# A change to a kernel

A Trainium2 kernel in Tile for eight cores. Each change is traced through the code before it is run; then its result is given, and at the end why.

## The inputs

From the reference program:

~~~python
D_MODEL = 1024
BATCH = 1
SEQ = 2048
DEPTH = 2
HEAD_DIM = 64
ATTN_WIDTH = D_MODEL
N_Q_HEADS = ATTN_WIDTH // HEAD_DIM
N_KV_HEADS = N_Q_HEADS // 4
Q_PER_KV = N_Q_HEADS // N_KV_HEADS
KV_WIDTH = N_KV_HEADS * HEAD_DIM
WINDOW = 128
ATTN_BLOCK = 128
D_INNER = D_MODEL
SSM_HEAD_DIM = 64
N_SSM_HEADS = D_INNER // SSM_HEAD_DIM
N_SSM_GROUPS = 2
SSM_HEADS_PER_GROUP = N_SSM_HEADS // N_SSM_GROUPS
D_STATE = 128
CONV_WIDTH = 4
CHUNK = 128
CONV_CH = D_INNER + 2 * N_SSM_GROUPS * D_STATE
MIX_WIDTH = ATTN_WIDTH + D_INNER
IN_SPLITS = tuple(int(s) for s in np.cumsum([ATTN_WIDTH, KV_WIDTH, KV_WIDTH, ATTN_WIDTH, D_INNER, CONV_CH]))
IN_WIDTH = IN_SPLITS[-1] + N_SSM_HEADS
DEEPNORM_ALPHA = (2.0 * DEPTH) ** 0.25
DEEPNORM_BETA = (8.0 * DEPTH) ** -0.25
LN_EPS = 1e-5
RMS_EPS = 1e-5
kernel_name = "hybrid_swa_sink_ssd_deepnorm"
_drawn_inputs = setup_float32
def setup_float32(seed: int = 0) -> dict:
    key = jax.random.key(0)
    ks = jax.random.split(key, 12)
    f32 = jnp.float32
    x = jax.random.normal(ks[0], (BATCH, SEQ, D_MODEL), f32)
    w_in = jax.random.normal(ks[1], (DEPTH, D_MODEL, IN_WIDTH), f32) * D_MODEL ** -0.5
    conv_w = jax.random.normal(ks[2], (DEPTH, CONV_WIDTH, CONV_CH), f32) * CONV_WIDTH ** -0.5
    conv_b = jax.random.normal(ks[3], (DEPTH, CONV_CH), f32) * 0.02
    dt0 = jnp.exp(jax.random.uniform(ks[4], (DEPTH, N_SSM_HEADS), f32) * (jnp.log(0.1) - jnp.log(0.001)) + jnp.log(0.001))
    dt_bias = dt0 + jnp.log(-jnp.expm1(-dt0))
    a_log = jnp.log(jax.random.uniform(ks[5], (DEPTH, N_SSM_HEADS), f32, 1.0, 16.0))
    d_skip = 1.0 + 0.1 * jax.random.normal(ks[6], (DEPTH, N_SSM_HEADS), f32)
    ssm_norm_w = 1.0 + 0.02 * jax.random.normal(ks[7], (DEPTH, D_INNER), f32)
    sinks = jax.random.normal(ks[8], (DEPTH, N_Q_HEADS), f32)
    w_out = jax.random.normal(ks[9], (DEPTH, MIX_WIDTH, D_MODEL), f32) * (MIX_WIDTH ** -0.5 * DEEPNORM_BETA)
    ln_g = 1.0 + 0.02 * jax.random.normal(ks[10], (DEPTH, D_MODEL), f32)
    ln_b = 0.02 * jax.random.normal(ks[11], (DEPTH, D_MODEL), f32)
    return {"x": x, "w_in": w_in, "conv_w": conv_w, "conv_b": conv_b, "dt_bias": dt_bias,
            "a_log": a_log, "d_skip": d_skip, "ssm_norm_w": ssm_norm_w, "sinks": sinks,
            "w_out": w_out, "ln_g": ln_g, "ln_b": ln_b}
def setup_float32(seed=0):
    import zlib
    import numpy as np
    out = dict(_drawn_inputs(seed))
    spreads = {}
    factors = {'conv_b': 5.864, 'ssm_norm_w': 8.0, 'sinks': 67.087}
    for name, (base, spread) in spreads.items():
        noise = np.random.default_rng([zlib.crc32(name.encode()), seed]).standard_normal(out[name].shape)
        drawn = base * np.exp(spread * noise) if base else spread * noise
        out[name] = __import__('jax').numpy.asarray(drawn.astype(out[name].dtype))
    for name, factor in factors.items():
        out[name] = (out[name] * factor).astype(out[name].dtype)
    return out
def setup_inputs():
    return {k: jnp.asarray(v).astype(jnp.bfloat16) for k, v in setup_float32(0).items()}
~~~

## The kernel

This version passes the check below. Parts that the changes do not touch are left out, as marked.

~~~python
import numpy as np
import ml_dtypes
import concourse.bass as bass
import concourse.tile as tile
from concourse import mybir
F32 = mybir.dt.float32
BF16 = mybir.dt.bfloat16
U8 = mybir.dt.uint8
ALU = mybir.AluOpType
ACTF = mybir.ActivationFunctionType
# ... lines 11 to 17 stand in the diff
    p = np.arange(128)
    bf = ml_dtypes.bfloat16
    r, c = p[:, None], p[None, :]
    le = (r <= c).astype(np.float32)
    gt = (r > c).astype(np.float32)
    cbf = np.zeros((128, 512), bf)
# ... lines 24 to 28 left out
    cf = np.concatenate([((r - c) % 128).astype(np.float32), le, gt, np.ones((128, 128), np.float32)], 1)
# ... lines 30 to 37 left out
def kernel(tc, ins, outs):
    nc = tc.nc
    V, S, G, T, SY = nc.vector, nc.scalar, nc.gpsimd, nc.tensor, nc.sync
    cons = {k: nc.inline_tensor(v, name="c_" + k) for k, v in _constants().items()}
    x, w_in, w_out = ins["x"], ins["w_in"], ins["w_out"]
    out = outs[0]
# ... lines 44 to 50 stand in the diff
        psS = st.enter_context(tc.psum_pool(name="psS", bufs=1))
        ptp = st.enter_context(tc.psum_pool(name="ptp", bufs=2))
        pid_s = SY.partition_id()
        pid_g = G.partition_id()
        def mm_tile():
            return pmm.tile([128, 512], F32, name="mm", tag="mm")
        def tp_tile():
            return ptp.tile([128, 1024], BF16, name="tp", tag="tp")
        xtok = [lp.tile([128, 1024], BF16, name=f"xtok{b}", tag=f"xtok{b}") for b in range(2)]
        for b in range(2):
# ... lines 61 to 71 stand in the diff
        def load_next(parts=1):
            i = wnext[0]
            if i >= len(WCH):
                return
            wnext[0] += 1
            l, c0 = WCH[i]
            if c0 >= 0:
                t = wp.tile([128, 8, 512], BF16, name="w", tag="w")
                src = w_in[l, :, c0:c0 + 512].rearrange("(k p) c -> p k c", p=128)
                n = 8 // parts
                for q in range(parts):
                    SY.dma_start(out=t[:, q * n:(q + 1) * n, :], in_=src[:, q * n:(q + 1) * n, :])
            else:
                r0 = (-1 - c0) * 512
                t = wp.tile([128, 4, 1024], BF16, name="w", tag="w")
                SY.dma_start(out=t[:], in_=w_out[l, r0:r0 + 512, :].rearrange("(c p) m -> p c m", p=128))
            wtile[(l, c0)] = t
        load_next(4)
        core = cp.tile([128, 8], F32, name="core")
# ... lines 91 to 97 stand in the diff
        G.dma_start(out=vrA[0:96, :], in_=ins["conv_w"].rearrange("l k (c p) -> (l k c) p", p=128))
        b4 = cp.tile([128, 4, 32], BF16, name="b4")
        for i, nm in enumerate(("dt_bias", "a_log", "d_skip", "sinks")):
            G.dma_start(out=b4[:, i, :], in_=ins[nm].rearrange("l h -> (l h)").partition_broadcast(128))
# ... lines 102 to 158 stand in the diff
        V.tensor_scalar(cwb[:], tp[:, :96], 0.5, None, ALU.mult)
        def build_diag(l):
            d = lp.tile([128, 48, 128], BF16, name="diag", tag="diag")
            for t0, t1 in ((8, 12), (0, 8)):
                for k in range(4):
                    G.affine_select(out=d[:, k * 12 + t0:k * 12 + t1, :],
                                    in_=cwb[:, l * 48 + k * 12 + t0:l * 48 + k * 12 + t1].unsqueeze(2)
                                    .to_broadcast([128, t1 - t0, 128]),
# ... lines 167 to 173 stand in the diff
        bigrow = cp.tile([1, 256], BF16, name="bigrow")
        V.tensor_scalar(bigrow[:], ones[:], core[0:1, 4:5], None, ALU.mult)
        sel = cp.tile([24, 3], BF16, name="sel")
        V.tensor_copy(sel[:], core[0:24, 1:4])
        flag = core[:, 0:1]
        bf = cp.tile([128, 4, 2, 16], F32, name="bf")
# ... lines 180 to 182 left out
        V.tensor_scalar(ae[:], ae[:], -1.0, None, ALU.mult)
        nsink = cp.tile([128, 2, 16], F32, name="nsink")
        V.tensor_scalar(nsink[:], bf[:, 3], -1.0, None, ALU.mult)
        dcol = cp.tile([128, 2, 8], F32, name="dcol")
        for a in range(2):
            V.tensor_copy(dcol[64 * a:64 * a + 64], bf[64 * a:64 * a + 64, 2].rearrange(
# ... lines 189 to 203 stand in the diff
                t = lp.tile([128, 1024], BF16, name=tag, tag=tag)
                G.dma_start(out=t[:], in_=ins[nm][l].partition_broadcast(128))
# ... lines 206 to 215 stand in the diff
                            channel_multiplier=1)
            wdt = wdt2[:, l]
            pd = mm_tile()
            for b in range(2):
                for k in range(8):
                    T.matmul(pd[:, b * 16:b * 16 + 16], lhsT=xT[:, k, 4 + 128 * b:132 + 128 * b], rhs=wdt[:, k, :],
# ... lines 222 to 234 left out
            dAb = lp.tile([128, 2, 16], BF16, name="dAb", tag="dAb")
            V.tensor_copy(dAb[:], dA[:])
            pc = mm_tile()
            for i in range(3):
                T.matmul(pc[:, i * 32:(i + 1) * 32], lhsT=cf[:, 128 + i * 128:256 + i * 128],
                         rhs=dA[:].rearrange("p b h -> p (b h)"), start=True, stop=True)
            ex = lp.tile([128, 3, 2, 16], F32, name="ex", tag="ex")
            S.activation(ex[:].rearrange("p a b h -> p (a b h)"), pc[:, 0:96], ACTF.Exp)
# ... lines 243 to 263 stand in the diff
                    o = (c % 4) * 128
                    for k in range(8):
                        T.matmul(ps[:, :259], lhsT=wx[:, k, o:o + 128], rhs=xT[:, k, 1:260],
                                 start=k == 0, stop=k == 7)
                    xr = sp.tile([128, 260], BF16, name="xr", bufs=3)
                    S.copy(xr[:, 0:259], ps[:, :259])
                    pcv = mm_tile()
                    T.matmul(pcv[:, :256], lhsT=brow[0:1, l, c * 128:(c + 1) * 128], rhs=ones[:], start=True, stop=False)
                    for t in range(4):
                        T.matmul(pcv[:, :256], lhsT=diag[:, t * 12 + c, :], rhs=xr[:, t:t + 256],
                                 start=False, stop=t == 3)
                    th = sp.tile([128, 256], BF16, name="th", bufs=3)
                    S.activation(th[:], pcv[:, :256], ACTF.Tanh)
# ... lines 277 to 369 stand in the diff
                    ps = mm_tile()
                    for k in range(8):
                        T.matmul(ps[:, :256], lhsT=wq[:, k, g * 128:(g + 1) * 128],
# ... lines 373 to 381 stand in the diff
                        kv = 2 * kp + gp
                        pe = sp.tile([128, 4, 128], F32, name="pe", tag="f2", bufs=2)
                        P = sp.tile([128, 4, 128], BF16, name="P")
                        for s in range(2):
                            Sps = psS.tile([128, 2, 256], F32, name=f"S{s}", tag=f"S{s}")
                            pr = slice(64 * s, 64 * s + 64)
# ... lines 388 to 409 left out
                        tp = tp_tile()
                        for i in range(4):
                            T.transpose(tp[:, i * 128:(i + 1) * 128], P[:, i, :], ident)
                        tv = tp[:, 0:512].rearrange("p (i t) -> p i t", i=4)
# ... lines 414 to 419 left out
                        for s in range(2):
                            for gi in range(2):
                                i, j = 2 * s + gi, 4 * gp + 2 * gi + s
                                o = av[:, j * 64:(j + 1) * 64]
                                T.matmul(o, lhsT=po[:, i, :], rhs=vsb[:, b, kv * 64:(kv + 1) * 64],
                                         start=True, stop=False)
                                T.matmul(o, lhsT=pp[:, i, :], rhs=vprev, start=False, stop=True)
                    es = sp.tile([128, 8], F32, name="es")
                    V.tensor_tensor(es[:], bf[:, 3, l, 8 * kp:8 * kp + 8], mx[:], ALU.add)
                    S.activation(es[:], es[:], ACTF.Exp)
# ... lines 430 to 439 stand in the diff
                    ps = mm_tile()
                    for k in range(8):
                        T.matmul(ps[:, :256], lhsT=wz[:, k, g * 128:(g + 1) * 128],
                                 rhs=xT[:, k, 4:260], start=k == 0, stop=k == 7)
                    th = sp.tile([128, 256], BF16, name="th", bufs=3)
                    S.activation(th[:], ps[:, :256], ACTF.Tanh, scale=0.5)
                    V.scalar_tensor_tensor(gz[:, g, :], th[:], 1.0, ps[:, :256], ALU.add, ALU.mult)
                load_next()
                at = attT[kp]
                for b in (1, 0):
# ... lines 450 to 490 stand in the diff
                    t1 = sp.tile([128, 8, 64], BF16, name="t1", tag="b1", bufs=4)
                    V.tensor_tensor(t1[:], po_[:].rearrange("p (h d) -> p h d", h=8), bc8(ecs[:, c, hs]), ALU.mult)
                    py = mm_tile()
                    T.matmul(py[:], lhsT=ident, rhs=t1[:].rearrange("p h d -> p (h d)"), start=True, stop=False)
                    for k in range(4):
# ... lines 496 to 502 stand in the diff
                    S.activation(sq[:], gt[:, g, :], ACTF.Square, accum_out=ss[:, g:g + 1])
                V.tensor_scalar(ss[:], ss[:], 1.0 / 512, 4.0e-5, ALU.mult, ALU.add)
                rs = sp.tile([128, 2], F32, name="rs")
                G.tensor_tensor(rs[:], ss[:], neghalf[:], ALU.pow)
                gn = sp.tile([128, 1024], BF16, name="gn", tag="b2", bufs=3)
                for g in range(2):
                    V.scalar_tensor_tensor(gn[:, g * 512:(g + 1) * 512], gt[:, g, :], rs[:, g:g + 1],
                                           wnb[:, g * 512:(g + 1) * 512], ALU.mult, ALU.mult)
                tp = tp_tile()
                for k in range(8):
# ... lines 513 to 522 stand in the diff
                for n in range(2):
                    if (b == 0) == last:
                        ps = psS.tile([128, 512], F32, name=f"S{n}", tag=f"S{n}")
                    else:
                        ps = mm_tile()
# ... lines 528 to 538 left out
                V.bn_aggr(mv[:], bst[:].rearrange("p a b -> p (a b)"))
                rstd = sp.tile([128, 1], F32, name="rstd")
                V.tensor_scalar(rstd[:], mv[:, 1:2], 1.0e-5, None, ALU.add)
                G.tensor_tensor(rstd[:], rstd[:], neghalf[:, 0:1], ALU.pow)
                if not last:
# ... lines 544 to 553 stand in the diff
                    for k in range(8):
                        dst = xT_n[:, k, 4 + 128 * b:132 + 128 * b]
                        src = tp[:, k * 128:(k + 1) * 128]
                        if k % 2:
# ... lines 558 to 566 stand in the diff
                        ob = lp.tile([128, 512], BF16, name=f"ob{b}{n}", tag=f"ob{b}{n}")
# ... lines 568 to 581 stand in the diff
~~~

## The check

Each version is built for the chip and then run in the instruction-level simulator with its race detector on. The run must end, and the outputs must be finite and agree with the reference within bounds. A version can fail by a data race, a semaphore race, a deadlock, NaN or inf, wrong values, a read of memory that it has not written, or a refusal by the build. The simulator fills memory that was never written with NaN and refuses most reads of bytes that still belong to an earlier tile. Tile gives a tile its slot at its first write; tiles of one tag take their slots in the order in which the code first writes them, while other ready work may be reordered; a deadlock over slots is found when the kernel is built. The race detector takes semaphore waits and drains, with what follows from them, as order. Queue order serves between TensorE's matmuls and transposes, except in the row-tile case below; on another engine it does not order a compute instruction's write after an earlier compute instruction's read, whatever the distance. It also counts as data races, when nothing orders them, two engines on one PSUM bank and 32-partition quadrant, reads included; two matmuls from different row tiles of one tiling mode into one bank and quadrant; and two Pool instructions in which different Q7 cores both read or both write the same 16 partitions, the cores being counted from each operand's start partition. A wait on an engine's compute instruction covers its earlier compute instructions. Most reads of SBUF or PSUM bytes last written under another tensor's name are refused, padding included.

## Change 1, to the kernel above

~~~diff
--- before.py
+++ after.py
@@ -11,7 +11,7 @@
 AX = mybir.AxisListType
 GROUPS = [list(range(8))]
 ALPHA = (2.0 * 2) ** 0.25
-NEG = -1.0e30
+NBUF = 8
 def input_shard_spec():
     return {}
 def _constants():
@@ -44,7 +44,7 @@
     from contextlib import ExitStack
     with ExitStack() as st:
         cp = st.enter_context(tc.sbuf_pool(name="const", bufs=1))
-        wp = st.enter_context(tc.sbuf_pool(name="wts", bufs=7))
+        wp = st.enter_context(tc.sbuf_pool(name="wts", bufs=NBUF))
         lp = st.enter_context(tc.sbuf_pool(name="layer", bufs=1))
         sp = st.enter_context(tc.sbuf_pool(name="work", bufs=2))
         pmm = st.enter_context(tc.psum_pool(name="pmm", bufs=4))
@@ -61,11 +61,14 @@
             SY.dma_start(out=xtok[b][:], in_=x[0, bass.ds(pid_s * 256 + 128 * b, 128), :])
         cbf = cp.tile([128, 512], BF16, name="cbf")
         S.dma_start(out=cbf[:], in_=cons["cbf"][:, :])
+        cf = cp.tile([128, 512], F32, name="cf")
+        S.dma_start(out=cf[:], in_=cons["cf"][:, :])
+        dist = cf[:, 0:128]
         ident, le_b, gt_b = cbf[:, 0:128], cbf[:, 128:256], cbf[:, 256:384]
         mask_u8 = cbf[:, 384:512].bitcast(U8).rearrange("p (a t) -> p a t", a=2)
         WCH = []
         for l in range(2):
-            WCH += [(l, c) for c in (1024, 4608, 3584, 4096, 0, 512, 1536, 2048, 2560, 3072)]
+            WCH += [(l, c) for c in (1024, 0, 4608, 2560, 3072, 3584, 512, 4096, 1536, 2048)]
             WCH += [(l, -1 - r) for r in range(4)]
         wtile = {}
         wnext = [0]
@@ -91,7 +94,7 @@
         SY.dma_start(out=core[:], in_=cons["core"][bass.ds(pid_s, 1), :, :].rearrange("o p t -> (o p) t"))
         load_next(2)
         wdt2 = cp.tile([128, 2, 8, 16], BF16, name="wdt2")
-        halo24 = lp.tile([24, 1024], BF16, name="halo24", tag="halo24")
+        halo24 = lp.tile([24, 1024], BF16, name="halo24", tag="halo0")
         for r in range(8):
             S.dma_start(out=halo24[3 * r:3 * r + 3, :], in_=x[0, r * 256 + 253:r * 256 + 256, :])
         vrA = cp.tile([120, 128], BF16, name="vrA")
@@ -102,57 +105,11 @@
         S.dma_start(out=wdt2[:, 0], in_=w_in[0, :, 5120:5136].rearrange("(k p) c -> p k c", p=128))
         brow = cp.tile([1, 2, 1536], BF16, name="brow")
         G.dma_start(out=brow[:], in_=ins["conv_b"].rearrange("l c -> (l c)").rearrange("(o l c) -> o l c", o=1, l=2))
-        cf = cp.tile([128, 512], F32, name="cf")
-        S.dma_start(out=cf[:], in_=cons["cf"][:, :])
-        dist = cf[:, 0:128]
-        for _ in range(5):
+        for _ in range(NBUF - 2):
             load_next()
         vrB = cp.tile([16, 128], BF16, name="vrB")
         G.dma_start(out=vrB[0:8, :], in_=ins["ln_g"][0].rearrange("(c p) -> c p", p=128))
         G.dma_start(out=vrB[8:16, :], in_=ins["ln_b"][0].rearrange("(c p) -> c p", p=128))
-        xT = lp.tile([128, 8, 260], BF16, name="xT", tag="xT")
-        for b in range(2):
-            tp = tp_tile()
-            for k in range(8):
-                T.transpose(tp[:, k * 128:(k + 1) * 128], xtok[b][:, k * 128:(k + 1) * 128], ident)
-            tv = tp[:].rearrange("p (k t) -> p k t", k=8)
-            if b == 0:
-                V.tensor_copy(xT[:, :, 4:132], tv)
-            else:
-                S.copy(xT[:, :, 132:260], tv)
-        def kv_project(l, xT):
-            wkv = wtile[(l, 1024)]
-            kT = lp.tile([128, 2, 256], BF16, name="kT", tag="kT")
-            vsb = lp.tile([128, 2, 256], BF16, name="vsb", tag="vsb")
-            hm = lp.tile([128, 768], BF16, name="hm", tag="hm")
-            kTs = lp.tile([128, 2, 256], BF16, name="kTs", tag="kTs")
-            for kp in range(2):
-                ps = mm_tile()
-                for k in range(8):
-                    T.matmul(ps[:, :256], lhsT=wkv[:, k, kp * 128:(kp + 1) * 128], rhs=xT[:, k, 4:260],
-                             start=k == 0, stop=k == 7)
-                S.copy(kT[:, kp, :], ps[:, :256])
-            ps = mm_tile()
-            for b in (1, 0):
-                for k in range(8):
-                    T.matmul(ps[:, b * 256:(b + 1) * 256], lhsT=xT[:, k, 4 + 128 * b:132 + 128 * b],
-                             rhs=wkv[:, k, 256:512], start=k == 0, stop=k == 7)
-            S.copy(vsb[:].rearrange("p b c -> p (b c)"), ps[:])
-            load_next()
-            S.dma_start(out=kTs[64:128, :, :], in_=kT[0:64, :, :])
-            S.dma_start(out=kTs[0:64, :, :], in_=kT[64:128, :, :])
-            return kT, kTs, vsb, hm
-        def kv_send(kT, kTs, vsb, hm):
-            G.tensor_copy(hm[:, 0:256].rearrange("p (a t) -> p a t", a=2), kT[:, :, 128:256])
-            G.tensor_copy(hm[:, 256:512].rearrange("p (a t) -> p a t", a=2), kTs[:, :, 128:256])
-            G.tensor_copy(hm[:, 512:768], vsb[:, 1, :])
-            kvall = lp.tile([128, 8, 768], BF16, name="kvall", tag="kvall")
-            with tc.collective(replica_groups=GROUPS, shared_outs=[kvall[:]], sems=1) as cc:
-                inc = cc.remote_dma_broadcast_einops(kvall[:], hm[:], remote_sem=cc.sems[0],
-                                                     repeat="R p f -> S p R f")
-                cc.wait_inc(cc.sems[0], inc, acquire=[kvall[:]])
-            return kvall
-        kvt = kv_project(0, xT)
         tp = tp_tile()
         T.transpose(tp[:, :96], vrA[0:96, :], ident[:96, :96])
         cwb = cp.tile([128, 96], BF16, name="cwb")
@@ -167,7 +124,78 @@
                                     compare_op=ALU.is_equal, fill=0.0, base=0, pattern=[[0, t1 - t0], [-1, 128]],
                                     channel_multiplier=1)
             return d
-        diag = build_diag(0)
+        xT = lp.tile([128, 8, 260], BF16, name="xT", tag="xT")
+        for b in range(2):
+            tp = tp_tile()
+            for k in range(8):
+                T.transpose(tp[:, k * 128:(k + 1) * 128], xtok[b][:, k * 128:(k + 1) * 128], ident)
+            tv = tp[:].rearrange("p (k t) -> p k t", k=8)
+            if b == 0:
+                V.tensor_copy(xT[:, :, 4:132], tv)
+            else:
+                S.copy(xT[:, :, 132:260], tv)
+        def open_exchange(l):
+            kvall = lp.tile([128, 8, 768], BF16, name="kvall", tag="kvall")
+            stin = lp.tile([128, 8, 132], BF16, name="stin", tag="stin")
+            prev = lp.tile([128, 8, 128], BF16, name="prev", tag="prev")
+            outs_ = [kvall, stin, prev]
+            if l == 0:
+                outs_.append(lp.tile([24, 1024], BF16, name="halo_n", tag="halo1"))
+            cm = tc.collective(replica_groups=GROUPS, shared_outs=[t[:] for t in outs_], sems=len(outs_))
+            return cm, cm.__enter__(), outs_
+        def exchange(cc, i, dst, src, **how):
+            inc = cc.remote_dma_broadcast_einops(dst[:], src, remote_sem=cc.sems[i], **how)
+            cc.wait_inc(cc.sems[i], inc, acquire=[dst[:]])
+        def v_project(l, xT, vsb, b):
+            wkv = wtile[(l, 1024)]
+            ps = mm_tile()
+            for k in range(8):
+                T.matmul(ps[:, 0:256], lhsT=xT[:, k, 4 + 128 * b:132 + 128 * b],
+                         rhs=wkv[:, k, 256:512], start=k == 0, stop=k == 7)
+            S.copy(vsb[:, b, :], ps[:, 0:256])
+        def k_project(l, xT, kT, kTs):
+            wkv = wtile[(l, 1024)]
+            for kp in range(2):
+                ps = mm_tile()
+                for k in range(8):
+                    T.matmul(ps[:, :256], lhsT=wkv[:, k, kp * 128:(kp + 1) * 128], rhs=xT[:, k, 4:260],
+                             start=k == 0, stop=k == 7)
+                V.tensor_copy(kT[:, kp, :], ps[:, :256])
+                S.copy(kTs[64:128, kp, :], ps[0:64, :256])
+                S.copy(kTs[0:64, kp, :], ps[64:128, :256])
+        def zs_project(l, xT, gzs, b, n):
+            wz = wtile[(l, 2560 + 512 * n)]
+            ps = mm_tile()
+            for k in range(8):
+                T.matmul(ps[:], lhsT=xT[:, k, 4 + 128 * b:132 + 128 * b], rhs=wz[:, k, :],
+                         start=k == 0, stop=k == 7)
+            th = sp.tile([128, 512], BF16, name="th5", tag="b1", bufs=4)
+            S.activation(th[:], ps[:], ACTF.Tanh, scale=0.5)
+            V.scalar_tensor_tensor(gzs[:, b, n * 512:(n + 1) * 512], th[:], 1.0, ps[:], ALU.add, ALU.mult)
+        def projections(l, xT, cc, kvall):
+            kT = lp.tile([128, 2, 256], BF16, name="kT", tag="kT")
+            kTs = lp.tile([128, 2, 256], BF16, name="kTs", tag="kTs")
+            vsb = lp.tile([128, 2, 256], BF16, name="vsb", tag="vsb")
+            hm = lp.tile([128, 768], BF16, name="hm", tag="hm")
+            gzs = lp.tile([128, 2, 1024], BF16, name="gzs", tag="gzs")
+            v_project(l, xT, vsb, 1)
+            if l > 0:
+                zs_project(l, xT, gzs, 1, 0)
+                zs_project(l, xT, gzs, 1, 1)
+            k_project(l, xT, kT, kTs)
+            v_project(l, xT, vsb, 0)
+            load_next()
+            G.tensor_copy(hm[:, 512:768], vsb[:, 1, :])
+            G.tensor_copy(hm[:, 0:256].rearrange("p (a t) -> p a t", a=2), kT[:, :, 128:256])
+            G.tensor_copy(hm[:, 256:512].rearrange("p (a t) -> p a t", a=2), kTs[:, :, 128:256])
+            exchange(cc, 0, kvall, hm[:], repeat="R p f -> S p R f")
+            return kT, kTs, vsb, gzs
+        def zs_rest(l, xT, gzs):
+            for n in range(2):
+                if l == 0:
+                    zs_project(l, xT, gzs, 1, n)
+                zs_project(l, xT, gzs, 0, n)
+                load_next()
         V.tensor_scalar(brow[:], brow[:], 0.5, None, ALU.mult)
         ones = cp.tile([1, 256], BF16, name="ones")
         V.memset(ones[:], 1.0)
@@ -189,15 +217,17 @@
                 "p l (k a) -> p l k a", a=2)[:, :, :, a])
         neghalf = cp.tile([128, 2], F32, name="neghalf")
         V.memset(neghalf[:], -0.5)
-        kvall = kv_send(*kvt)
         tp = tp_tile()
         T.transpose(tp[:, :16], vrB[:], ident[:16, :16])
         lnc = cp.tile([128, 16], F32, name="lnc")
         V.tensor_copy(lnc[:], tp[:, :16])
         alibi = cp.tile([128, 16, 128], F32, name="alibi")
         for h in range(16):
-            G.tensor_scalar(alibi[:, h, :], dist, float(2.0 ** (-8.0 * (h + 1) / 16)), None, ALU.mult)
+            V.tensor_scalar(alibi[:, h, :], dist, float(2.0 ** (-8.0 * (h + 1) / 16)), None, ALU.mult)
         S.dma_start(out=wdt2[:, 1], in_=w_in[1, :, 5120:5136].rearrange("(k p) c -> p k c", p=128))
+        cm, cc, ex_outs = open_exchange(0)
+        diag = build_diag(0)
+        proj = projections(0, xT, cc, ex_outs[0])
         for l in range(2):
             last = l == 1
             def bcd(nm, tag):
@@ -206,10 +236,11 @@
                 return t
             wnb, lng, lnb = bcd("ssm_norm_w", "wnb"), bcd("ln_g", "lng"), bcd("ln_b", "lnb")
             if l == 1:
-                kvt = kv_project(l, xT)
-                kvall = kv_send(*kvt)
+                cm, cc, ex_outs = open_exchange(l)
+                proj = projections(l, xT, cc, ex_outs[0])
                 diag = build_diag(1)
-            kT, kTs, vsb, hm = kvt
+            kvall, stin, prev = ex_outs[:3]
+            kT, kTs, vsb, gzs = proj
             diagD = lp.tile([128, 8, 128], BF16, name="diagD", tag="diagD")
             G.affine_select(out=diagD[:], in_=dcol[:, l, :].unsqueeze(2).to_broadcast([128, 8, 128]),
                             compare_op=ALU.is_equal, fill=0.0, base=0, pattern=[[0, 8], [-1, 128]],
@@ -243,21 +274,9 @@
             ecs, dte, cdec = ex[:, 0], ex[:, 1], ex[:, 2]
             dd0 = lp.tile([128, 16], F32, name="dd0", tag="dd0")
             V.tensor_tensor(dd0[:], dte[:, 0, :], cdec[:, 1, :], ALU.mult)
-            ph = mm_tile()
-            for k in range(8):
-                T.matmul(ph[:, k * 3:(k + 1) * 3], lhsT=halo24[:, k * 128:(k + 1) * 128], rhs=sel[:],
-                         start=True, stop=True)
-            if l == 0:
-                V.tensor_copy(xT[:, :, 1:4], ph[:, 0:24].rearrange("p (k t) -> p k t", k=8))
-            else:
-                fb = sp.tile([128, 8], F32, name="fb", bufs=1)
-                V.tensor_scalar(fb[:], lnc[:, 8:16], flag, None, ALU.mult)
-                for k in range(8):
-                    V.tensor_scalar(xT[:, k, 1:4], ph[:, k * 3:(k + 1) * 3], lnc[:, k:k + 1],
-                                    fb[:, k:k + 1], ALU.mult, ALU.add)
             xsT = lp.tile([128, 8, 256], BF16, name="xsT", tag="xsT")
             bcT = lp.tile([128, 4, 256], BF16, name="bcT", tag="bcT")
-            for ch in (2, 0, 1):
+            def xbc_chunk(ch):
                 wx = wtile[(l, 3584 + 512 * ch)]
                 for c in range(ch * 4, ch * 4 + 4):
                     ps = mm_tile()
@@ -277,93 +296,8 @@
                     dst = xsT[:, c, :] if c < 8 else bcT[:, c - 8, :]
                     V.scalar_tensor_tensor(dst, th[:], 1.0, pcv[:, :256], ALU.add, ALU.mult)
                 load_next()
-            def bch(ap):
-                return ap.unsqueeze(2).to_broadcast([128, 16, 64])
-            xdt, btok = [], []
-            for c in range(2):
-                tp = tp_tile()
-                for k in range(8):
-                    T.transpose(tp[:, k * 128:(k + 1) * 128], xsT[:, k, c * 128:(c + 1) * 128], ident)
-                a = lp.tile([128, 16, 64], BF16, name=f"xdt{c}", tag=f"xdt{c}")
-                V.tensor_tensor(a[:], tp[:].rearrange("p (h d) -> p h d", h=16), bch(dt[:, c, :]), ALU.mult)
-                tb = tp_tile()
-                for g in range(2):
-                    T.transpose(tb[:, g * 128:(g + 1) * 128], bcT[:, g, c * 128:(c + 1) * 128], ident)
-                bt = sp.tile([128, 256], BF16, name="btok")
-                S.copy(bt[:], tb[:, 0:256])
-                xdt.append(a)
-                btok.append(bt)
-            xd0 = sp.tile([128, 16, 64], BF16, name="xdd", tag="b2", bufs=3)
-            G.tensor_tensor(xd0[:], xdt[0][:], bch(dd0[:]), ALU.mult)
-            xd1 = sp.tile([128, 16, 64], BF16, name="xdd", tag="b2", bufs=3)
-            V.tensor_tensor(xd1[:], xdt[1][:], bch(dte[:, 1, :]), ALU.mult)
-            msg = lp.tile([128, 8, 132], BF16, name="msg", tag="msg")
-            def bc8(ap):
-                return ap.unsqueeze(2).to_broadcast([128, 8, 64])
-            for g in range(2):
-                hs = slice(g * 8, g * 8 + 8)
-                ps = mm_tile()
-                T.matmul(ps[:], lhsT=btok[1][:, g * 128:(g + 1) * 128],
-                         rhs=xd1[:, hs, :].rearrange("p h d -> p (h d)"), start=True, stop=False)
-                T.matmul(ps[:], lhsT=btok[0][:, g * 128:(g + 1) * 128],
-                         rhs=xd0[:, hs, :].rearrange("p h d -> p (h d)"), start=False, stop=True)
-                S.copy(msg[:, g * 4:(g + 1) * 4, 0:128], ps[:].rearrange("p (o f) -> p o f", o=4))
-            dec = sp.tile([128, 8, 2], F32, name="dec", bufs=1)
-            V.tensor_tensor(dec[:], cdec[:, 0, :].rearrange("p (o h) -> p o h", o=8),
-                            cdec[:, 1, :].rearrange("p (o h) -> p o h", o=8), ALU.mult)
-            V.tensor_copy(msg[:, :, 128:130], dec[:])
-            V.tensor_tensor(msg[:, :, 130:132], dec[:], msg[:, :, 128:130], ALU.subtract)
-            stin = lp.tile([128, 8, 132], BF16, name="stin", tag="stin")
-            with tc.collective(replica_groups=GROUPS, shared_outs=[stin[:]], sems=1) as cc:
-                inc = cc.remote_dma_broadcast_einops(stin[:], msg[:], remote_sem=cc.sems[0],
-                                                     rearrange="R p S f -> S p R f")
-                cc.wait_inc(cc.sems[0], inc, acquire=[stin[:]])
-            carry = sp.tile([128, 8, 2, 64], F32, name="carry", tag="f4")
-            V.memset(carry[:, 0, :, :], 0.0)
-            rdec = sp.tile([128, 8, 2], F32, name="rdec", bufs=1)
-            V.tensor_tensor(rdec[:], stin[:, :, 128:130], stin[:, :, 130:132], ALU.add)
-            for r in range(7):
-                for h in range(2):
-                    V.scalar_tensor_tensor(carry[:, r + 1, h, :], carry[:, r, h, :],
-                                           rdec[:, r, h:h + 1],
-                                           stin[:, r, h * 64:(h + 1) * 64], ALU.mult, ALU.add)
-            pmsg = lp.tile([128, 8, 128], BF16, name="pmsg", tag="pmsg")
-            V.tensor_copy(pmsg[:], carry[:].rearrange("p r h d -> p r (h d)"))
-            prev = lp.tile([128, 8, 128], BF16, name="prev", tag="prev")
-            with tc.collective(replica_groups=GROUPS, shared_outs=[prev[:]], sems=1) as cc:
-                inc = cc.remote_dma_broadcast_einops(prev[:], pmsg[:], remote_sem=cc.sems[0],
-                                                     rearrange="R p S f -> S p R f")
-                cc.wait_inc(cc.sems[0], inc, acquire=[prev[:]])
-            kvh = lp.tile([128, 768], BF16, name="kvh", tag="kvh")
-            G.tensor_copy(kvh[:], kvall[:].rearrange("p r f -> p (r f)")[:, bass.ds(((pid_g + 7) % 8) * 768, 768)])
-            late = lp.tile([128, 24, 256], BF16, name="late", tag="kvall")
-            attT = [late[:, 0:4], late[:, 4:8]]
-            ssmT = late[:, 8:16]
-            gzs = late[:, 16:24].rearrange("p (c a) t -> p c (a t)", c=2)
-            MT = []
-            def decay(c):
-                pcb = mm_tile()
-                for g in range(2):
-                    T.matmul(pcb[:, g * 128:(g + 1) * 128], lhsT=bcT[:, g, c * 128:(c + 1) * 128],
-                             rhs=bcT[:, 2 + g, c * 128:(c + 1) * 128], start=True, stop=True)
-                cbm = sp.tile([128, 2, 128], BF16, name="cbm")
-                V.tensor_tensor(cbm[:], pcb[:, 0:256].rearrange("p (g t) -> p g t", g=2),
-                                le_b.unsqueeze(1).to_broadcast([128, 2, 128]), ALU.mult)
-                m = lp.tile([128, 16, 128], BF16, name=f"MT{c}", tag=f"MT{c}")
-                for q4 in range(4):
-                    hs = slice(q4 * 4, q4 * 4 + 4)
-                    R = sp.tile([128, 4, 128], BF16, name="R", tag="b1", bufs=4)
-                    G.affine_select(out=R[:], in_=dAb[:, c, hs].unsqueeze(2).to_broadcast([128, 4, 128]),
-                                    compare_op=ALU.is_ge, fill=0.0, base=0, pattern=[[0, 4], [1, 128]],
-                                    channel_multiplier=-1)
-                    ps = mm_tile()
-                    T.matmul(ps[:], lhsT=gt_b, rhs=R[:].rearrange("p h t -> p (h t)"), start=True, stop=True)
-                    lx = sp.tile([128, 4, 128], BF16, name="lx", tag="b1", bufs=4)
-                    S.activation(lx[:].rearrange("p h t -> p (h t)"), ps[:], ACTF.Exp)
-                    V.tensor_tensor(m[:, hs, :], lx[:],
-                                    cbm[:, q4 // 2, :].unsqueeze(1).to_broadcast([128, 4, 128]), ALU.mult)
-                MT.append(m)
-            for kp in range(2):
+            qTs = {}
+            def q_project(kp):
                 wq = wtile[(l, 512 * kp)]
                 qT = lp.tile([128, 4, 256], BF16, name=f"qT{kp}", tag=f"qT{kp}")
                 for g in range(4):
@@ -373,9 +307,12 @@
                                  rhs=xT[:, k, 4:260], start=k == 0, stop=k == 7)
                     S.activation(qT[:, g, :], ps[:, :256], ACTF.Copy, scale=-0.125)
                 load_next()
-                an = {}
-                for b in (1, 0):
+                qTs[kp] = qT
+            an = {}
+            def attend(kp, b):
+                if True:
                     av = mm_tile()
+                    qT = qTs[kp]
                     mx = sp.tile([128, 8], F32, name="mx")
                     sm = sp.tile([128, 8], F32, name="sm")
                     for gp in range(2):
@@ -430,10 +367,11 @@
                     den = sp.tile([128, 8], F32, name="den")
                     V.tensor_tensor(den[:], sm[:], es[:], ALU.add)
                     V.reciprocal(den[:], den[:])
-                    a_ = sp.tile([128, 8, 64], BF16, name="an", bufs=3)
+                    a_ = sp.tile([128, 8, 64], BF16, name="an", bufs=4)
                     V.scalar_tensor_tensor(a_[:], av[:].rearrange("p (h d) -> p h d", h=8), 0.5,
                                            den[:].unsqueeze(2).to_broadcast([128, 8, 64]), ALU.mult, ALU.mult)
-                    an[b] = a_
+                    an[kp, b] = a_
+            def gate(kp):
                 wz = wtile[(l, 1536 + 512 * kp)]
                 gz = lp.tile([128, 4, 256], BF16, name="gz", tag="gz")
                 for g in range(4):
@@ -450,41 +388,131 @@
                     tp = tp_tile()
                     for g in range(4):
                         T.transpose(tp[:, g * 128:(g + 1) * 128],
-                                    an[b][:, 2 * g:2 * g + 2, :].rearrange("p h d -> p (h d)"), ident)
+                                    an[kp, b][:, 2 * g:2 * g + 2, :].rearrange("p h d -> p (h d)"), ident)
                     V.tensor_tensor(at[:, :, b * 128:(b + 1) * 128], tp[:, 0:512].rearrange("p (g t) -> p g t", g=4),
                                     gz[:, :, b * 128:(b + 1) * 128], ALU.mult)
-                decay(kp)
-            for n in range(2):
-                wz = wtile[(l, 2560 + 512 * n)]
-                for b in range(2):
+            def decay(c):
+                pcb = mm_tile()
+                for g in range(2):
+                    T.matmul(pcb[:, g * 128:(g + 1) * 128], lhsT=bcT[:, g, c * 128:(c + 1) * 128],
+                             rhs=bcT[:, 2 + g, c * 128:(c + 1) * 128], start=True, stop=True)
+                cbm = sp.tile([128, 2, 128], BF16, name="cbm")
+                V.tensor_tensor(cbm[:], pcb[:, 0:256].rearrange("p (g t) -> p g t", g=2),
+                                le_b.unsqueeze(1).to_broadcast([128, 2, 128]), ALU.mult)
+                m = mid[:, 16 * c:16 * c + 16, :]
+                for q4 in range(4):
+                    hs = slice(q4 * 4, q4 * 4 + 4)
+                    R = sp.tile([128, 4, 128], BF16, name="R", tag="b1", bufs=4)
+                    G.affine_select(out=R[:], in_=dAb[:, c, hs].unsqueeze(2).to_broadcast([128, 4, 128]),
+                                    compare_op=ALU.is_ge, fill=0.0, base=0, pattern=[[0, 4], [1, 128]],
+                                    channel_multiplier=-1)
                     ps = mm_tile()
-                    for k in range(8):
-                        T.matmul(ps[:], lhsT=xT[:, k, 4 + 128 * b:132 + 128 * b], rhs=wz[:, k, :],
-                                 start=k == 0, stop=k == 7)
-                    th = sp.tile([128, 512], BF16, name="th5", tag="b1", bufs=4)
-                    S.activation(th[:], ps[:], ACTF.Tanh, scale=0.5)
-                    V.scalar_tensor_tensor(gzs[:, b, n * 512:(n + 1) * 512], th[:], 1.0, ps[:], ALU.add, ALU.mult)
-                load_next()
+                    T.matmul(ps[:], lhsT=gt_b, rhs=R[:].rearrange("p h t -> p (h t)"), start=True, stop=True)
+                    lx = sp.tile([128, 4, 128], BF16, name="lx", tag="b1", bufs=4)
+                    S.activation(lx[:].rearrange("p h t -> p (h t)"), ps[:], ACTF.Exp)
+                    V.tensor_tensor(m[:, hs, :], lx[:],
+                                    cbm[:, q4 // 2, :].unsqueeze(1).to_broadcast([128, 4, 128]), ALU.mult)
+            ph = mm_tile()
+            for k in range(8):
+                T.matmul(ph[:, k * 3:(k + 1) * 3], lhsT=halo24[:, k * 128:(k + 1) * 128], rhs=sel[:],
+                         start=True, stop=True)
+            if l == 0:
+                V.tensor_copy(xT[:, :, 1:4], ph[:, 0:24].rearrange("p (k t) -> p k t", k=8))
+            else:
+                fb = sp.tile([128, 8], F32, name="fb", bufs=1)
+                V.tensor_scalar(fb[:], lnc[:, 8:16], flag, None, ALU.mult)
+                for k in range(8):
+                    V.tensor_scalar(xT[:, k, 1:4], ph[:, k * 3:(k + 1) * 3], lnc[:, k:k + 1],
+                                    fb[:, k:k + 1], ALU.mult, ALU.add)
+            q_project(0)
+            attend(0, 1)
+            xbc_chunk(2)
+            zs_rest(l, xT, gzs)
+            kvh = lp.tile([128, 768], BF16, name="kvh", tag="kvh")
+            G.tensor_copy(kvh[:], kvall[:].rearrange("p r f -> p (r f)")[:, bass.ds(((pid_g + 7) % 8) * 768, 768)])
+            attend(0, 0)
+            xbc_chunk(0)
+            q_project(1)
+            attend(1, 1)
+            xbc_chunk(1)
+            def bch(ap):
+                return ap.unsqueeze(2).to_broadcast([128, 16, 64])
+            xdt, btok = [], []
+            for c in range(2):
+                tp = tp_tile()
+                for k in range(8):
+                    T.transpose(tp[:, k * 128:(k + 1) * 128], xsT[:, k, c * 128:(c + 1) * 128], ident)
+                a = lp.tile([128, 16, 64], BF16, name=f"xdt{c}", tag=f"xdt{c}")
+                V.tensor_tensor(a[:], tp[:].rearrange("p (h d) -> p h d", h=16), bch(dt[:, c, :]), ALU.mult)
+                tb = tp_tile()
+                for g in range(2):
+                    T.transpose(tb[:, g * 128:(g + 1) * 128], bcT[:, g, c * 128:(c + 1) * 128], ident)
+                bt = sp.tile([128, 256], BF16, name="btok")
+                S.copy(bt[:], tb[:, 0:256])
+                xdt.append(a)
+                btok.append(bt)
+            xd0 = sp.tile([128, 16, 64], BF16, name="xdd", tag="b2", bufs=3)
+            G.tensor_tensor(xd0[:], xdt[0][:], bch(dd0[:]), ALU.mult)
+            xd1 = sp.tile([128, 16, 64], BF16, name="xdd", tag="b2", bufs=3)
+            V.tensor_tensor(xd1[:], xdt[1][:], bch(dte[:, 1, :]), ALU.mult)
+            msg = lp.tile([128, 8, 132], BF16, name="msg", tag="msg")
+            def bc8(ap):
+                return ap.unsqueeze(2).to_broadcast([128, 8, 64])
+            for g in range(2):
+                hs = slice(g * 8, g * 8 + 8)
+                ps = mm_tile()
+                T.matmul(ps[:], lhsT=btok[1][:, g * 128:(g + 1) * 128],
+                         rhs=xd1[:, hs, :].rearrange("p h d -> p (h d)"), start=True, stop=False)
+                T.matmul(ps[:], lhsT=btok[0][:, g * 128:(g + 1) * 128],
+                         rhs=xd0[:, hs, :].rearrange("p h d -> p (h d)"), start=False, stop=True)
+                S.copy(msg[:, g * 4:(g + 1) * 4, 0:128], ps[:].rearrange("p (o f) -> p o f", o=4))
+            dec = sp.tile([128, 8, 2], F32, name="dec", bufs=1)
+            V.tensor_tensor(dec[:], cdec[:, 0, :].rearrange("p (o h) -> p o h", o=8),
+                            cdec[:, 1, :].rearrange("p (o h) -> p o h", o=8), ALU.mult)
+            V.tensor_copy(msg[:, :, 128:130], dec[:])
+            V.tensor_tensor(msg[:, :, 130:132], dec[:], msg[:, :, 128:130], ALU.subtract)
+            exchange(cc, 1, stin, msg[:], rearrange="R p S f -> S p R f")
+            carry = sp.tile([128, 8, 2, 64], F32, name="carry", tag="f4")
+            V.memset(carry[:, 0, :, :], 0.0)
+            rdec = sp.tile([128, 8, 2], F32, name="rdec", bufs=1)
+            V.tensor_tensor(rdec[:], stin[:, :, 128:130], stin[:, :, 130:132], ALU.add)
+            for r in range(7):
+                for h in range(2):
+                    V.scalar_tensor_tensor(carry[:, r + 1, h, :], carry[:, r, h, :],
+                                           rdec[:, r, h:h + 1],
+                                           stin[:, r, h * 64:(h + 1) * 64], ALU.mult, ALU.add)
+            pmsg = lp.tile([128, 8, 128], BF16, name="pmsg", tag="pmsg")
+            V.tensor_copy(pmsg[:], carry[:].rearrange("p r h d -> p r (h d)"))
+            exchange(cc, 2, prev, pmsg[:], rearrange="R p S f -> S p R f")
+            attend(1, 0)
+            mid = lp.tile([128, 48, 128], BF16, name="mid", tag="diag")
+            for c in range(2):
+                decay(c)
             xds = sp.tile([128, 16, 64], BF16, name="xdd", tag="b2", bufs=3)
             G.tensor_tensor(xds[:], xdt[0][:], bch(dte[:, 0, :]), ALU.mult)
-            s0 = lp.tile([128, 16, 64], BF16, name="s0", tag="s0")
+            s0 = mid[:, 32:40, :].rearrange("p a t -> p (a t)").rearrange("p (h d) -> p h d", h=16)
             for g in range(2):
                 hs = slice(g * 8, g * 8 + 8)
                 ps = mm_tile()
                 T.matmul(ps[:], lhsT=btok[0][:, g * 128:(g + 1) * 128],
                          rhs=xds[:, hs, :].rearrange("p h d -> p (h d)"), start=True, stop=True)
                 S.copy(s0[:, hs, :].rearrange("p h d -> p (h d)"), ps[:])
-            prev1 = lp.tile([128, 16, 64], BF16, name="prev1", tag="prev1")
+            late = lp.tile([128, 16, 256], BF16, name="late", tag="kvall")
+            attT = [late[:, 0:4], late[:, 4:8]]
+            ssmT = late[:, 8:16]
+            gate(0)
+            gate(1)
+            prev1 = mid[:, 40:48, :].rearrange("p a t -> p (a t)").rearrange("p (h d) -> p h d", h=16)
             pv0 = prev[:].rearrange("p o (h d) -> p (o h) d", h=2)
             tmp1 = sp.tile([128, 16, 64], F32, name="tmp1", tag="f4")
             G.tensor_tensor(tmp1[:], pv0, bch(cdec[:, 0, :]), ALU.mult)
-            G.tensor_tensor(prev1[:], tmp1[:], s0[:], ALU.add)
+            G.tensor_tensor(prev1, tmp1[:], s0, ALU.add)
             for c in (0, 1):
                 gt = sp.tile([128, 2, 512], BF16, name="gt", tag="b2", bufs=3)
                 ss = sp.tile([128, 2], F32, name="ss")
                 for g in range(2):
                     hs = slice(g * 8, g * 8 + 8)
-                    pvc = pv0 if c == 0 else prev1[:]
+                    pvc = pv0 if c == 0 else prev1
                     po_ = mm_tile()
                     T.matmul(po_[:], lhsT=bcT[:, 2 + g, c * 128:(c + 1) * 128],
                              rhs=pvc[:, hs, :].rearrange("p h d -> p (h d)"), start=True, stop=True)
@@ -496,7 +524,7 @@
                         T.matmul(py[:, k * 128:(k + 1) * 128], lhsT=xsT[:, 4 * g + k, c * 128:(c + 1) * 128],
                                  rhs=diagD[:, 4 * g + k, :], start=False, stop=False)
                     for h in range(8):
-                        T.matmul(py[:, h * 64:(h + 1) * 64], lhsT=MT[c][:, g * 8 + h, :], rhs=xdt[c][:, g * 8 + h, :],
+                        T.matmul(py[:, h * 64:(h + 1) * 64], lhsT=mid[:, 16 * c + g * 8 + h, :], rhs=xdt[c][:, g * 8 + h, :],
                                  start=False, stop=h == 7)
                     V.tensor_tensor(gt[:, g, :], py[:], gzs[:, c, g * 512:(g + 1) * 512], ALU.mult)
                     sq = sp.tile([128, 512], BF16, name="sq", tag="b1", bufs=4)
@@ -513,10 +541,18 @@
                     T.transpose(tp[:, k * 128:(k + 1) * 128], gn[:, k * 128:(k + 1) * 128], ident)
                 S.copy(ssmT[:, :, c * 128:(c + 1) * 128], tp[:].rearrange("p (k t) -> p k t", k=8))
             wo = [wtile[(l, -1 - i)] for i in range(4)]
+            if last:
+                cm.__exit__(None, None, None)
+                fins = [wp.tile([128, 8, 512], BF16, name="fin", tag="w") for _ in range(3)]
+                fd = lp.tile([128, 48, 128], BF16, name="fin3", tag="diag")
+                fins.append(fd[:, 0:32, :].rearrange("p a t -> p (a t)").rearrange("p (r t) -> p r t", r=8))
+                cm = tc.collective(replica_groups=GROUPS, shared_outs=[t[:] for t in fins], sems=4)
+                cc = cm.__enter__()
             if not last:
                 xT_n = lp.tile([128, 8, 260], BF16, name="xT_n", tag="xT")
                 xtok_n = [None, None]
-                halo_n = lp.tile([24, 1024], BF16, name="halo24", tag="halo24")
+                nrms = {}
+                halo_n = ex_outs[3]
             for b in ((0, 1) if last else (1, 0)):
                 r = sp.tile([128, 1024], F32, name="r", tag="f4")
                 bst = sp.tile([128, 2, 6], F32, name="bst")
@@ -544,10 +580,7 @@
                     nrm = sp.tile([128, 1024], BF16, name="nrm", tag="nrm")
                     V.tensor_scalar(nrm[:], r[:], mv[:, 0:1], rstd[:], ALU.subtract, ALU.mult)
                     if b == 1:
-                        with tc.collective(replica_groups=GROUPS, shared_outs=[halo_n[:]], sems=1) as cc:
-                            inc = cc.remote_dma_broadcast_einops(halo_n[:], nrm[125:128, :], remote_sem=cc.sems[0],
-                                                                 repeat="R p f -> S (R p) f")
-                            cc.wait_inc(cc.sems[0], inc, acquire=[halo_n[:]])
+                        exchange(cc, 3, halo_n, nrm[125:128, :], repeat="R p f -> S (R p) f")
                     tp = tp_tile()
                     for k in range(8):
                         T.transpose(tp[:, k * 128:(k + 1) * 128], nrm[:, k * 128:(k + 1) * 128], ident)
@@ -558,9 +591,7 @@
                             S.activation(dst, src, ACTF.Identity, bias=lnc[:, 8 + k:9 + k], scale=lnc[:, k:k + 1])
                         else:
                             V.tensor_scalar(dst, src, lnc[:, k:k + 1], lnc[:, 8 + k:9 + k], ALU.mult, ALU.add)
-                    xtok_n[b] = lp.tile([128, 1024], BF16, name=f"xtok{b}", tag=f"xtok{b}")
-                    G.tensor_tensor(xtok_n[b][:], nrm[:], lng[:], ALU.mult)
-                    G.tensor_tensor(xtok_n[b][:], xtok_n[b][:], lnb[:], ALU.add)
+                    nrms[b] = nrm
                 else:
                     for n in range(2):
                         cs = slice(n * 512, (n + 1) * 512)
@@ -568,14 +599,16 @@
                         V.tensor_scalar(ob[:], r[:, cs], mv[:, 0:1], rstd[:], ALU.subtract, ALU.mult)
                         V.tensor_tensor(ob[:], ob[:], lng[:, cs], ALU.mult)
                         V.tensor_tensor(ob[:], ob[:], lnb[:, cs], ALU.add)
-                        fin = wp.tile([128, 8, 512], BF16, name="fin", tag="w")
-                        with tc.collective(replica_groups=GROUPS, shared_outs=[fin[:]], sems=1) as cc:
-                            inc = cc.remote_dma_broadcast_einops(fin[:], ob[:], remote_sem=cc.sems[0],
-                                                                 repeat="R p f -> S p R f")
-                            cc.wait_inc(cc.sems[0], inc, acquire=[fin[:]])
+                        fin = fins[2 * b + n]
+                        exchange(cc, 2 * b + n, fin, ob[:], repeat="R p f -> S p R f")
                         ov = out[0].rearrange("(r b p) d -> b p r d", r=8, b=2)[b]
                         SY.dma_start(out=ov[:, :, cs], in_=fin[:])
+            cm.__exit__(None, None, None)
             for _ in range(4):
                 load_next()
             if not last:
+                for b in (1, 0):
+                    xtok_n[b] = lp.tile([128, 1024], BF16, name=f"xtok{b}", tag=f"xtok{b}")
+                    G.tensor_tensor(xtok_n[b][:], nrms[b][:], lng[:], ALU.mult)
+                    G.tensor_tensor(xtok_n[b][:], xtok_n[b][:], lnb[:], ALU.add)
                 xT, xtok, halo24 = xT_n, xtok_n, halo_n
~~~

### Trace

1. Hunks in order.
   - `NEG` becomes `NBUF = 8`; pool `wts` goes from 7 to 8 slots.
   - `cf` loads earlier; `WCH` is reordered; `halo24` takes tag `halo0`; `NBUF - 2` preloads.
   - `kv_project`/`kv_send` become `open_exchange`, `exchange`, `v_project`, `k_project`, `zs_project`, `projections`, `zs_rest`. The `kTs` DMAs become ScalarE copies; `gzs` gets its own tile.
   - `alibi` moves to VectorE. One collective stays open per layer with 3 or 4 semaphores; a second serves the four `fins`.
   - The layer body becomes functions called in a new order. `an` gets 4 slots. `MT`, `s0`, `prev1` move into `mid`, tag `diag`; `late` shrinks to 16 rows, tag `kvall`.
   - `xtok_n` writes move after the exit.

2. Weight order. Could a tile be used before its load, or a load wait on a later use? Preloads: 1 + 1 + 6 = 8, so 1024, 0, 4608, 2560, 3072, 3584, 512, 4096. Uses in layer 0: 1024 in `projections`, then 0, 4608 (`xbc_chunk(2)`), 2560, 3072, 3584, 512, 4096, 1536, 2048. Each use is followed by one `load_next()`, so load 9 (1536) needs the slot of 1024, load 10 that of 0, and load 18 that of 2048. The four loads at the end reach 22, needing the four `wo` slots. Loads 15 to 22 are layer 1's first eight, so the early `zs_project(1, ...)` finds 2560 and 3072 present. The count closes.

3. Layer 1 ends at load 28. The slots then hold 512, 4096, 1536, 2048 and four `wo` tiles. The three `fin` tiles need three slots; the first four tiles have had their last reads in `q_project(1)`, `xbc_chunk(1)` and `gate`. The `wo` tiles, still needed, keep theirs, and later `load_next` calls return. No slot cycle here.

4. Tag `diag`. `diag` is last read by `xbc_chunk(1)`; `mid` is first written in `decay(0)`, later in code. Rows 0:16 and 16:32 hold the two `m`, 32:40 `s0`, 40:48 `prev1`; 8 × 128 = 1024 = 16 × 64, so the shapes agree. The reader `mid[:, 16 * c + g * 8 + h, :]` runs from 0 to 31. `fd` comes after every `mid` reader; its 32 × 128 = 8 × 512 matches `fin`, and the store reads only those bytes, under `fin3`.

5. Tag `kvall`. `late` is written by `gate` after `kvall` was read into `kvh`, but the collective over `kvall` is still open. Could a peer still write there? `exchange(cc, 0, ...)` waits for the full increment with `acquire=[dst[:]]` before `kvh` is copied, and `late` follows that read. All peers' messages have then arrived, so no remote write remains. Whether `__exit__` touches `kvall` itself is not shown. If it did, `late` would wait on a later event and a cycle would follow; no printed line says so.

6. `k_project` reads one PSUM tile by VectorE (`V.tensor_copy(kT...)`) and by ScalarE twice. Reads of one bank and quadrant by two engines collide, as the Trainium skill's PSUM page says. Both accesses are to one tile, and Tile serializes same-bank pairs of different engines within a tensor. `S.copy(kTs[64:128...], ps[0:64...])` shifts start partitions between quadrant starts, with 64 partitions; it is a PSUM read and an SBUF bf16 write, and dim 0 steps one row. The two halves cover all 128 partitions of `kTs` with the same swap that the DMAs made.

7. `gzs`: layer 0 writes (b=1, n) and (b=0, n) for n=0,1 in `zs_rest`; layer 1 writes b=1 in `projections` and b=0 in `zs_rest`. All four quarters precede the `gt` product. Layer 1's first write follows layer 0's last read.

8. `attend(0, 1)` runs before `kvh` exists in layer 0. Is it read there? Block 1's previous block is on the core itself, but the lines choosing `vprev` are left out. `attend(0, 0)` follows the `kvh` copy. `an` holds (0,1), (0,0), (1,1), (1,0) until the gates: four slots, four live tiles. `qTs` selects the right tile; tags `qT0` and `qT1` are distinct.

9. Halo: `ph` is computed and `xT[:, :, 1:4]` written before the first `xbc_chunk`, which reads 1:260. `q_project` and `projections` read only 4:260. Layer 0's receive tile `halo1` is distinct from `halo0`, so the message may land while the old halo exists.

10. Semaphores. Layer 0 has outs `kvall, stin, prev, halo_n` and sems 0 to 3; exchanges use 0, 1, 2, 3 once each. Layer 1 has three, used once each, then exits before the `fins` collective with `2 * b + n` = 0..3. Entries and exits pair up; the layer-0 exit precedes `open_exchange(1)`. No semaphore of one collective serves two exchanges.

11. Sources of sends: `hm` is rewritten only in layer 1; both `nrm` slots are held till the `xtok_n` writes; each `ob` has its own tag. `xtok_n` first writes follow the residual reads of the old `xtok`, and `lng`/`lnb` are replaced only in layer 1.

12. PSUM: `pmm` 4 banks, `S0` and `S1` 2, `ptp` 2 of 2048 bytes: 8 in all. `b1`, `b2` and `f4` users keep short lives; `xd0`, `xd1` and `xds` fit three slots, with the first two free before `gt` and `gn`.

13. SBUF growth in bytes: `wts` +8192, `gzs` +4096, `an` +1024, `halo1` +2048, `MT` −8192, `s0` and `prev1` −4096, so +3072. Printed tiles give about 20.4 KiB for const, 64 for wts, 83 for layer and about 38 for work, before the tiles on left-out lines. That lies near the 208 KiB that the SBUF page calls usable, and the left-out tiles (`po`, `pp`, `dt`) decide it, so the total cannot be formed. A refusal for space stays open.

14. Pool work: the three `hm` copies start at partition 0 with disjoint columns, so cores keep their own partitions. `alibi` on VectorE reads `dist`, written by the earlier `cf` load. `prev1` on GpSimd uses SBUF operands only.

15. No printed line yields a fault. The riskiest new access is `late` writing over `kvall` inside an open collective, closed by the acquire in `exchange` before the `kvh` copy. Left over are the space total and the effect of a late exit, both met at the build. The forecast is a pass, with a build refusal the chief alternative.

Verdict before the run: it passes the check (chance of passing: 66 in 100).

### Result

The version was refused by the build.

~~~text
ValueError: Not enough space for pool "work" with 42.125 kb per partition, max_allocated=0 in MemoryType.SB. There was 40.5 kb per partition left
Pool allocated at kernel.py:57
~~~

## Trying a fix

Step 13 left this open. The message gives pool `work` 42.125 KiB and the space left 40.5 KiB, so 1664 bytes per partition are missing. Per partition the change adds 8192 bytes for the eighth `wts` slot, 4096 for `gzs`, 2048 for `halo1` and 1024 for `an`. It frees 8192 by `MT` and 4096 by `s0` and `prev1`. The net is +3072, more than the spare space. Moving `gzs` out of `late` set free no bytes: `late` now takes 8192, but its slot stays at the 12288 of `kvall`. A repair must free 1664 bytes. The tile `gz` takes 2048 and is used only inside `gate`, after `late` exists, so it can lie in that idle tail. `NBUF`, `halo1` and the four `an` slots then stay.

~~~diff
--- before.py
+++ after.py
@@ -374,5 +374,5 @@
             def gate(kp):
                 wz = wtile[(l, 1536 + 512 * kp)]
-                gz = lp.tile([128, 4, 256], BF16, name="gz", tag="gz")
+                gz = late[:, 16 + 4 * kp:20 + 4 * kp]
                 for g in range(4):
                     ps = mm_tile()
@@ -498,5 +498,5 @@
                          rhs=xds[:, hs, :].rearrange("p h d -> p (h d)"), start=True, stop=True)
                 S.copy(s0[:, hs, :].rearrange("p h d -> p (h d)"), ps[:])
-            late = lp.tile([128, 16, 256], BF16, name="late", tag="kvall")
+            late = lp.tile([128, 24, 256], BF16, name="late", tag="kvall")
             attT = [late[:, 0:4], late[:, 4:8]]
             ssmT = late[:, 8:16]
~~~

The `gz` tag disappears and frees 2048 bytes against 1664 missing, which leaves 384. `late` grows to 24 × 256 × 2 = 12288 bytes, exactly the size of `kvall`, so that slot does not grow. Each `gate` writes its own four rows before reading them. `late` may now be first written by `gz` instead of `at`, still after `kvh`. The main risk is a hidden second fault: a slot cycle if closing the collective still touches `kvall`. Chance of passing: 66 in 100.

The patched version passed the check.

The run confirms the arithmetic: the version builds, ends and agrees with the reference, without a slot cycle; the patched version was not run on a chip. It cures the fault and keeps all of the change. It gives up one freedom: `gz` now shares the slot of `kvall`, so its writes wait for the `kvh` copy, and its rows stay taken until `late` ends.

## Why change 1 failed

The rule that decides the case is in the message: what a pool asks for must fit in what the pools before it leave. The limit of about 208 KiB is that of the Trainium skill's SBUF page. Tiles of one tag take a slot of the largest size among them.

Of the growth, 1024 bytes fall in "work" and 2048 in the pools before it. The kernel before the change therefore needed 41.125 KiB there and had 42.5 left: a margin of 1408 bytes, which protected it.

On a chip. The build refuses this version, so no program exists and nothing reaches a chip.

The trace in hindsight. Step 13 went wrong. It found the growth, +3072, correctly, but ended with "so the total cannot be formed" and left the refusal open, and step 15 then forecast a pass. Its own figures, 20.4 + 64 + 83 + 38, make about 205.4 KiB. It wrote only that this "lies near the 208 KiB", without the sum and without the roughly 2.6 KiB that it leaves for the tiles not printed.

Recounted without padding, the tiles whose declarations are printed take 20718 (const), 65536 (wts), 84672 (layer) and 38464 (work): 209390 of about 212,800 bytes. The step called `po` and `pp` undecided, yet the printed `lhsT=po[:, i, :]` and `lhsT=pp[:, i, :]`, with `i` up to 3 and 128 columns, imply about 1024 bytes each in BF16. With two buffers in "work" that is 4096 more, 213486, already above the limit; the tags and buffer counts are an inference.

Step 5 words the acquire as a wait that `exchange` performs. `cc.wait_inc` executes nothing; the `kvh` copy, as a reader of `kvall`, is held. Its conclusion stands: the patched version, which still writes `late` inside the open collective, passed.

To carry over. When a change adds slots or tiles to an SBUF plan within a few KiB of 208, add all pools in bytes, sizing tiles with unprinted declarations by their printed uses, before trusting the tiles it removes to pay for it.
